# A change to a kernel

A Trainium2 kernel in raw Bass. Each change is traced through the code before it is run; then its result is given, and at the end why.

## The inputs

From the reference program:

~~~python
D_MODEL = 1024
BATCH = 1
SEQ = 1024
DEPTH = 1
DEC_BATCH = 1
DEC_SEQ = 32
PAST_LEN = 256
CHUNK = 64
HEAD_DIM = 64
H_A = 8
KV_A = 2
GROUP_A = H_A // KV_A
WINDOW = 128
WIN_CHUNKS = WINDOW // CHUNK
BAND = (WIN_CHUNKS + 1) * CHUNK
H_B = 8
SB_BLOCK = 128
N_BUCKETS = 32
MAX_DIST = 128
D_FF = ((8 * D_MODEL + 3 * 256 - 1) // (3 * 256)) * 256
W_QA = H_A * HEAD_DIM
W_KVA = KV_A * HEAD_DIM
W_B = H_B * HEAD_DIM
PROJ_SIZES = (W_QA, W_KVA, W_KVA, W_B, W_B, W_B, D_MODEL, D_MODEL)
PROJ_WIDTH = sum(PROJ_SIZES)
SCALE = 1.0 / math.sqrt(HEAD_DIM)
EPS = 1e-6
NEG = -1e30
kernel_name = 'hybrid_swa_sink_stickbreak_streaming_step'
_drawn_inputs = setup_inputs
def setup_inputs(seed: int = 0) -> dict:
    key = jax.random.key(seed)
    ks = jax.random.split(key, 20)
    f32 = jnp.float32
    nrm = lambda k, shape, s: jax.random.normal(k, shape, f32) * s
    gain = lambda k: 1.0 + nrm(k, (DEPTH, D_MODEL), 0.05)
    return {
        'x_prompt': nrm(ks[0], (BATCH, SEQ, D_MODEL), 1.0),
        'x_sample': nrm(ks[1], (DEC_BATCH, DEC_SEQ, D_MODEL), 1.0),
        'cache_swa_k': nrm(ks[2], (DEPTH, DEC_BATCH, WINDOW, KV_A, HEAD_DIM), 1.0),
        'cache_swa_v': nrm(ks[3], (DEPTH, DEC_BATCH, WINDOW, KV_A, HEAD_DIM), 1.0),
        'cache_sb_k': nrm(ks[4], (DEPTH, DEC_BATCH, PAST_LEN, H_B, HEAD_DIM), 1.0),
        'cache_sb_v': nrm(ks[5], (DEPTH, DEC_BATCH, PAST_LEN, H_B, HEAD_DIM), 1.0),
        'rel_bias': nrm(ks[6], (N_BUCKETS, H_A), 0.3),
        'attn_sink': nrm(ks[7], (DEPTH, H_A), 0.5),
        'norm_mix_pre': gain(ks[8]),
        'norm_mix_post': gain(ks[9]),
        'norm_ffn_pre': gain(ks[10]),
        'norm_ffn_post': gain(ks[11]),
        'w_in': nrm(ks[12], (DEPTH, D_MODEL, PROJ_WIDTH), D_MODEL ** -0.5),
        'w_branch_a': nrm(ks[13], (DEPTH, W_QA, D_MODEL), W_QA ** -0.5),
        'w_branch_b': nrm(ks[14], (DEPTH, W_B, D_MODEL), W_B ** -0.5),
        'w_out': nrm(ks[15], (DEPTH, D_MODEL, D_MODEL), D_MODEL ** -0.5),
        'w_gate_up': nrm(ks[16], (DEPTH, D_MODEL, 2 * D_FF), D_MODEL ** -0.5),
        'w_down': nrm(ks[17], (DEPTH, D_FF, D_MODEL), D_FF ** -0.5),
    }
def setup_inputs(seed=0):
    import zlib
    import numpy as np
    out = dict(_drawn_inputs(seed))
    spreads = {}
    factors = {'attn_sink': 64.0}
    for name, (base, spread) in spreads.items():
        noise = np.random.default_rng([zlib.crc32(name.encode()), seed]).standard_normal(out[name].shape)
        drawn = base * np.exp(spread * noise) if base else spread * noise
        out[name] = __import__('jax').numpy.asarray(drawn.astype(out[name].dtype))
    for name, factor in factors.items():
        out[name] = (out[name] * factor).astype(out[name].dtype)
    return out
~~~

## The kernel

This version passes the check below. Parts that the changes do not touch are left out, as marked.

~~~python
from contextlib import ExitStack
import math
import numpy as np
import concourse.bass as bass
from concourse import mybir
ACT = mybir.ActivationFunctionType
ALU = mybir.AluOpType
AX = mybir.AxisListType
F32 = mybir.dt.float32
F32R = mybir.dt.float32r
P = 128
D = 1024
SEQ = 1024
DEC = 32
# ... lines 15 to 17 left out
HD = 64
H_A, KV_A, H_B = 8, 2, 8
N_BUCKETS, MAX_DIST = 32, 128
D_FF = ((8 * D + 3 * 256 - 1) // (3 * 256)) * 256
# ... lines 22 to 24 left out
TOKENS = SEQ + DEC
NCH = 3
CW = TOKENS // NCH
KT = D // P
NBLK = SEQ // P
NT = NBLK + 1
ROWS = [P] * NBLK + [DEC]
REL = 384
HALF = 512
FT = D_FF // P
# ... lines 35 to 39 left out
CREDIT = 2
def past(count):
    return count + CREDIT
def chunk(c):
    return slice(c * CW, (c + 1) * CW)
def toks(t):
    return slice(t * P, t * P + ROWS[t])
def token_rows(prompt, sample, t):
    return prompt[0, toks(t), :] if t < NBLK else sample[0, :, :]
def build(nc, x_prompt, x_sample, cache_swa_k, cache_swa_v, cache_sb_k, cache_sb_v, rel_bias, attn_sink,
# ... lines 50 to 53 left out
    x1_dram = nc.dram_tensor("x1_scratch", [TOKENS, D], F32, kind="Internal").ap()
    gate_dram = nc.dram_tensor("gate_scratch", [2 * KT, P, TOKENS], F32, kind="Internal").ap()
    rel_dram = nc.dram_tensor("rel_scratch", [H_A, REL], F32, kind="Internal").ap()
    def sem(ctx, name):
        return ctx.enter_context(nc.semaphore(name))
    def sb(ctx, name, shape, dt=F32):
        return ctx.enter_context(nc.sbuf_tensor(name, shape, dt))
    def bank(ctx, name):
        return ctx.enter_context(nc.psum_tensor(name, [P, 512], F32))
    with ExitStack() as outer:
        ident = sb(outer, "ident", [P, P])
        epst = sb(outer, "epst", [P, 1])
        x_hi = sb(outer, "x_hi", [P, KT, TOKENS], F32R)
        x_lo = sb(outer, "x_lo", [P, KT, TOKENS], F32R)
        with ExitStack() as same:
            w_raw = sb(same, "w_raw", [P, 2, 3, KT, P])
        w_hi = sb(outer, "w_hi", [P, 3, KT, P], F32R)
        w_lo = sb(outer, "w_lo", [P, 3, KT, P], F32R)
# ... lines 72 to 74 left out
            xn = sb(same, "xn", [P, 2, D])
            junk = sb(same, "junk", [P, D])
            gain = sb(same, "gain", [P, D])
# ... lines 78 to 82 left out
        with ExitStack() as ctx:
# ... lines 84 to 87 left out
            stat = sb(ctx, "stat", [P, NT, 3])
            warm = sb(ctx, "warm", [P, 1])
            table_sb = sb(ctx, "table_sb", [N_BUCKETS, H_A])
            bias = sb(ctx, "bias", [P, H_A, 2 * P])
# ... lines 92 to 114 left out
            gain_loaded = sem(ctx, "gain_loaded")
# ... lines 116 to 119 left out
            squared = sem(ctx, "squared")
            rooted = sem(ctx, "rooted")
            inverted = sem(ctx, "inverted")
# ... lines 123 to 174 left out
            def _(sp):
                for mine in (kv_stored,):
                    sp.sem_inc(mine, CREDIT)
                def load(j, at):
                    sp.dma_start(w_raw[:, 1, SLOT[j], :, :], W[:, :, bass.ds(at, P)]).then_inc(raw_loaded[SLOT[j]], 16)
# ... lines 180 to 233 left out
            def _(pool):
                for mine in (lo_done,):
                    pool.sem_inc(mine, CREDIT)
                def lo(g, j):
                    pool.wait_ge(hi_done, past(g * NU + (j + 1)))
                    pool.tensor_tensor(w_lo[:, SLOT[j % NU], :, :], w_raw[:, 1, SLOT[j % NU], :, :], w_hi[:, SLOT[j % NU], :, :].bitcast(F32),
                                       ALU.subtract).then_inc(lo_done, 1)
                pool.memset(ident[:, :], 0.0).then_inc(zeroed, 1)
                pool.memset(epst[:, :], EPS).then_inc(ident_ready, 1)
                pool.wait_ge(zeroed, 1)
                pool.affine_select(out=ident[:, :], in_=ident[:, :], compare_op=ALU.not_equal, fill=1.0, base=0,
                                   pattern=[[-1, P]], channel_multiplier=1).then_inc(ident_ready, 1)
                lo(0, 0)
                pool.wait_ge(bias_loaded, 16)
                back = bias_back[:, :, :]
                pool.tensor_copy(bias[:, :, :], bass.AP(tensor=back.tensor, offset=back.offset + 2 * P - 1,
                                                        ap=[list(back.ap[0]), [2 * P, H_A], [-1, 2 * P]])).then_inc(bias_turned, 1)
                with pool.Fori(0, KV_A) as g:
                    for j in range(1, NU + 1):
                        lo(g, j)
            @block.scalar
            def _(act):
# ... lines 256 to 273 left out
                for t in range(NT + 1):
                    if t == 3:
                        hi(0, 0)
                    if t < NT:
# ... lines 278 to 281 left out
                        act.activation(junk[0:r, :], xtok[0:r, t % NX, :], ACT.Square,
                                       accum_out=stat[0:r, t, 0:1]).then_inc(squared, 1)
                        act.wait_ge(squared, t + 1)
                        act.activation(stat[0:r, t, 1:2], stat[0:r, t, 0:1], ACT.Sqrt, bias=epst[0:r, 0:1],
                                       scale=1.0 / D).then_inc(rooted, 1)
# ... lines 287 to 294 left out
                with act.Fori(0, KV_A) as g:
                    hi(g, 1)
                    hi(g, 2)
                    for j in range(NPROJ):
                        for c in range(NCH):
                            act.wait_ge(gemm_done, past(g * CH + (NCH * j + c + 1)))
                            for a in range(2):
                                if j < 2:
                                    dst, src = qs[0:HD, 2 * j + a, chunk(c)], gm[c][a * HD:(a + 1) * HD, 0:CW]
                                else:
                                    dst, src = kh[a * HD:(a + 1) * HD, chunk(c)], gm[c][0:HD, 0:CW]
# ... lines 306 to 310 left out
                    for i in range(NT + 1):
# ... lines 312 to 316 left out
                        if i >= 1:
                            for t in range(2):
# ... lines 319 to 321 left out
                                src = tb[s % 2][:, :].rearrange("p (n t) -> p n t", t=P)
# ... lines 323 to 334 left out
                        if i < NT:
                            for t in range(2):
# ... lines 337 to 339 left out
                                for a in range(2):
                                    act.activation(pr[0:q, b, a, cols(i)], lg[0:q, b, a, cols(i)], ACT.Exp,
                                                   bias=st[0:q, b, 1, a:a + 1], accum_out=st[0:q, b, 3, a:a + 1]).then_inc(exps, 1)
# ... lines 343 to 347 left out
            def _(pe):
# ... lines 349 to 455 left out
            def _(dve):
# ... lines 457 to 459 left out
                for t in range(NT + 1):
# ... lines 461 to 469 left out
                    if t >= 1:
                        for half in range(2):
# ... lines 472 to 474 left out
                            ks = slice(4 * half, 4 * half + 4)
# ... lines 476 to 536 left out
        with ExitStack() as ctx:
            NU = 5
# ... lines 539 to 556 left out
            gm = [bank(ctx, f"b_gm{n}") for n in range(NCH)]
            zb = [bank(ctx, f"b_zb{n}") for n in range(2)]
            tb = [bank(ctx, f"b_tb{n}") for n in range(2)]
            ob = bank(ctx, "b_ob")
            raw_loaded = [sem(ctx, f"b_raw_loaded{n}") for n in range(3)]
            hi_done = sem(ctx, "b_hi_done")
            lo_done = sem(ctx, "b_lo_done")
# ... lines 564 to 570 left out
            turned = sem(ctx, "b_turned")
# ... lines 572 to 582 left out
            block = ctx.enter_context(nc.Block())
            NIT = H_B // 2
# ... lines 585 to 606 left out
            def _(sp):
# ... lines 608 to 641 left out
            def _(pool):
                pool.sem_inc(masked, CREDIT)
                pool.sem_inc(lo_done, past(1))
                def lo(p, j):
                    pool.wait_ge(hi_done, past(p * NU + (j + 1)))
                    pool.tensor_tensor(w_lo[:, SLOT[j % NU], :, :], w_raw[:, 1, SLOT[j % NU], :, :], w_hi[:, SLOT[j % NU], :, :].bitcast(F32),
                                       ALU.subtract).then_inc(lo_done, 1)
                with pool.Fori(0, NIT) as p:
                    for j in range(1, NU):
                        lo(p, j)
                    for i in range(NT):
                        for a in range(2):
                            s, q = 2 * i + a, ROWS[i]
                            pool.wait_ge(z_read, past(p * NZ + piece(i, a, PIECES[i])))
                            pool.sem_inc(passed, 1)
                            for buf, slot, fill in ((fail, s % NF, 1.0), (wgt, s % NS, 0.0)):
                                diag = buf[0:q, slot, SEQ - q:SEQ]
                                pool.affine_select(out=diag, in_=diag, compare_op=ALU.is_gt, fill=fill, base=0,
                                                   pattern=[[-1, q]], channel_multiplier=1).then_inc(masked, 1)
                        if i == 6:
                            lo(p, NU)
            @block.scalar
            def _(act):
# ... lines 665 to 728 left out
            def _(pe):
# ... lines 730 to 834 left out
            def _(dve):
# ... lines 836 to 843 left out
                with dve.Fori(0, NIT) as p:
# ... lines 845 to 870 left out
                    for i in range(NT + 1):
                        if i >= 1:
                            q, b0 = ROWS[i - 1], blocks_of(i - 1)
                            dve.wait_ge(o_done, past(p * NT + (i - 1)))
                            for g in range(GROUPS[i - 1]):
                                for a in range(2):
                                    n = group(i - 1, a, g)
                                    dve.wait_ge(turned, past(p * NG + n + 1))
                                    src = tb[n % 2][:, :].rearrange("p (m t) -> p m t", t=P)
# ... lines 880 to 895 left out
        with ExitStack() as ctx:
# ... lines 897 to 899 left out
            raw = [w_raw[:, part, 2, :, :] for part in range(2)]
# ... lines 901 to 904 left out
            yb = [bank(ctx, f"m_yb{n}") for n in range(NCH)]
            raw_loaded = [sem(ctx, f"m_raw_loaded{n}") for n in range(2)]
# ... lines 907 to 910 left out
            hi_done = sem(ctx, "m_hi_done")
            lo_done = sem(ctx, "m_lo_done")
            y_done = sem(ctx, "m_y_done")
# ... lines 914 to 918 left out
            block = ctx.enter_context(nc.Block())
            U = 2
            NIT = KT // U
            UC = U * NCH
            @block.sync
            def _(sp):
                def load(it, j):
                    for b, w in enumerate((w_branch_a, w_branch_b)):
                        sp.dma_start(raw[j][:, b * HT:(b + 1) * HT, :], w[0].rearrange("(k p) n -> p k n", p=P)
                                     [:, :, bass.ds(it * (U * P) + j * P, P)]).then_inc(raw_loaded[j], 16)
                def load_gates(it, j):
                    for b in range(2):
                        sp.dma_start(gate[:, j, b, :], gate_dram[bass.ds(it * U + (b * KT + j), 1), :, :]
                                     .rearrange("o p t -> (o p) t")).then_inc(gate_loaded[j], 16)
                for j in range(U):
                    load(0, j)
                    load_gates(0, j)
                with sp.Fori(1, NIT) as it:
                    for j in range(U):
                        sp.wait_ge(lo_done, past(it * U + (j - U + 1)))
                        sp.sem_inc(passed, 1)
                        load(it, j)
                        sp.wait_ge(y_free, it * UC + j * NCH)
                        sp.sem_inc(passed, 1)
                        load_gates(it, j)
            @block.gpsimd
            def _(pool):
# ... lines 946 to 969 left out
            def _(act):
# ... lines 971 to 990 left out
                for c in range(NCH):
                    for k in range(KT):
                        act.activation(o_hi[:, k, chunk(c)], ot[:, k, chunk(c)], ACT.Copy).then_inc(o_hi_ready, 1)
# ... lines 994 to 998 left out
                with act.Fori(0, NIT - 1) as it:
                    merged(it, True)
                merged(NIT - 1, False)
            @block.tensor
            def _(pe):
                for mine in (y_done,):
                    pe.sem_inc(mine, CREDIT)
                with pe.Fori(0, NIT) as it:
                    for j in range(U):
                        pe.wait_ge(lo_done, past(it * U + (j + 1)))
                        for c in range(NCH):
                            pe.wait_ge(y_free, it * UC + (j * NCH + c + 1))
                            for y, ks in ((ya[c], range(HT)), (yb[c], range(HT, KT))):
                                for k in ks:
                                    if j == 0:
                                        pe.wait_ge(o_lo_ready, c * KT + k + 1)
                                    for n, (w, x) in enumerate(((w_hi, o_hi), (w_lo, o_hi), (w_hi, o_lo))):
                                        last = pe.matmul(y[:, 0:CW], w[:, j, k, :], x[:, k, chunk(c)],
                                                         start=(k == ks[0] and n == 0), stop=(k == ks[-1] and n == 2))
                            last.then_inc(y_done, 1)
            @block.vector
            def _(dve):
                for mine in (summed,):
                    dve.sem_inc(mine, CREDIT)
                dve.sem_inc(y_free, NCH)
                for c in range(NCH):
                    for k in range(KT):
                        dve.wait_ge(o_hi_ready, c * KT + k + 1)
                        dve.tensor_tensor(o_lo[:, k, chunk(c)], ot[:, k, chunk(c)], o_hi[:, k, chunk(c)].bitcast(F32),
                                          ALU.subtract).then_inc(o_lo_ready, 1)
                with dve.Fori(0, NIT) as it:
                    for j in range(U):
                        dve.wait_ge(gate_ready, past(it * U + (j + 1)))
                        for c in range(NCH):
                            r = j * NCH + c
                            dve.wait_ge(y_done, past(it * UC + (r + 1)))
                            dve.wait_ge(summed, past(it * UC + r))
                            dve.tensor_tensor(prod[:, r % 2, 0, :], ya[c][:, 0:CW], gate[:, j, 0, chunk(c)], ALU.mult)
                            dve.tensor_tensor(prod[:, r % 2, 1, :], yb[c][:, 0:CW], gate[:, j, 1, chunk(c)], ALU.mult).then_inc(y_free, 1)
                            dve.wait_ge(y_free, it * UC + (r + 1 + NCH))
# ... lines 1039 to 1066 stand in the diff
            xn_ready = sem(ctx, "o_xn_ready")
# ... lines 1068 to 1208 stand in the diff
            hi_done = sem(ctx, "f_hi_done")
            lo_done = sem(ctx, "f_lo_done")
            gu_done = sem(ctx, "f_gu_done")
            gu_free = sem(ctx, "f_gu_free")
            dn_done = sem(ctx, "f_dn_done")
            dn_free = sem(ctx, "f_dn_free")
            sig_ready = sem(ctx, "f_sig_ready")
            act_hi = sem(ctx, "f_act_hi")
            act_lo = sem(ctx, "f_act_lo")
            acc_zeroed = sem(ctx, "f_acc_zeroed")
            squared = sem(ctx, "f_squared")
            rooted = sem(ctx, "f_rooted")
            inverted = sem(ctx, "f_inverted")
            y_normed = sem(ctx, "f_y_normed")
            y_ready = sem(ctx, "f_y_ready")
            y_stored = [sem(ctx, f"f_y_stored{n}") for n in range(2)]
            passed = sem(ctx, "f_passed")
            block = ctx.enter_context(nc.Block())
# ... lines 1227 to 1243 stand in the diff
                            sp.wait_ge(y_ready, t - 1)
                        sp.dma_start(x1[0:ROWS[t], t % 2, :], x1_dram[toks(t), :]).then_inc(x1_loaded[t % 2], 16)
                    if t >= 1:
                        sp.wait_ge(y_ready, t)
                        sp.dma_start(token_rows(y_prompt, y_sample, t - 1), yn[0:ROWS[t - 1], (t - 1) % 2, :]
                                     ).then_inc(y_stored[(t - 1) % 2], 16)
                for n in range(2):
                    sp.wait_ge(y_stored[n], 16 * len(range(n, NT, 2)))
            @block.gpsimd
            def _(pool):
                for mine in (lo_done, act_lo):
                    pool.sem_inc(mine, CREDIT)
                def lo(it, j):
                    pool.wait_ge(hi_done, past(it * NU + (j + 1)))
                    pool.tensor_tensor(w_lo[:, j % 3, :, :].rearrange("p k n -> p (k n)"), raw[:, j % 2, :], w_hi[:, j % 3, :, :].rearrange("p k n -> p (k n)").bitcast(F32),
                                       ALU.subtract).then_inc(lo_done, 1)
                def act_parts(it, f):
                    for c in range(NCH):
                        pool.wait_ge(act_hi, past(it * (G * NCH) + (f * NCH + c + 1)))
                        pool.tensor_tensor(a_lo[:, f, chunk(c)], af[:, c, :], a_hi[:, f, chunk(c)].bitcast(F32),
                                           ALU.subtract).then_inc(act_lo, 1)
                def step(it, ahead):
                    lo(it, 1)
                    lo(it, 2)
                    act_parts(it, 0)
                    lo(it, 3)
                    lo(it, 4)
                    lo(it, 5)
                    act_parts(it, 1)
# ... lines 1273 to 1278 stand in the diff
                step(NIT - 1, False)
                for t, r in enumerate(ROWS):
                    pool.wait_ge(y_normed, t + 1)
                    pool.wait_ge(x1_loaded[t % 2], 16 * (t // 2 + 1))
                    pool.tensor_tensor(yn[0:r, t % 2, :], yn[0:r, t % 2, :], x1[0:r, t % 2, :], ALU.add).then_inc(y_ready, 1)
            @block.scalar
            def _(act):
                for mine in (hi_done, sig_ready, act_hi):
                    act.sem_inc(mine, CREDIT)
                def hi(it, j):
                    act.wait_ge(raw_loaded[j % 2], it * (16 * NU // 2) + 16 * (j // 2 + 1))
                    if j in (1, 2):
                        act.wait_ge(dn_done, past(it * DN))
                    elif j == 0:
                        act.wait_ge(gu_done, past(it * GU))
                    else:
                        act.wait_ge(gu_done, past(it * GU + (j - 2) * NCH))
                    act.activation(w_hi[:, j % 3, :, :].rearrange("p k n -> p (k n)"), raw[:, j % 2, :], ACT.Copy).then_inc(hi_done, 1)
                def gate(it, f):
                    for c in range(NCH):
                        act.wait_ge(gu_done, past(it * GU + (2 * f * NCH + c + 1)))
                        act.activation(sig[:, c, :], gm[c][:, 0:CW], ACT.Sigmoid).then_inc(sig_ready, 1)
                def act_parts(it, f):
                    for c in range(NCH):
                        act.wait_ge(gu_free, it * GU + (NCH + (2 * f + 1) * NCH + c + 1))
                        act.activation(a_hi[:, f, chunk(c)], af[:, c, :], ACT.Copy).then_inc(act_hi, 1)
                def step(it, ahead):
                    hi(it, 1)
                    gate(it, 0)
                    hi(it, 2)
                    act_parts(it, 0)
                    hi(it, 3)
                    gate(it, 1)
                    hi(it, 4)
                    hi(it, 5)
# ... lines 1314 to 1320 stand in the diff
                for t, r in enumerate(ROWS):
                    act.wait_ge(dn_free, 3 + (NIT - 1) * DN + 2 * (t + 1))
                    if t:
                        act.wait_ge(squared, t)
                    act.activation(junk[0:r, :], yacc[0:r, t, :], ACT.Square, accum_out=stat[0:r, t, 0:1]).then_inc(squared, 1)
                    act.wait_ge(squared, t + 1)
                    act.activation(stat[0:r, t, 1:2], stat[0:r, t, 0:1], ACT.Sqrt, bias=epst[0:r, 0:1],
# ... lines 1328 to 1362 stand in the diff
                            dve.wait_ge(sig_ready, past(it * (G * NCH) + (f * NCH + c + 1)))
                            dve.tensor_tensor(silu[:, c, :], gm[c][:, 0:CW], sig[:, c, :], ALU.mult).then_inc(gu_free, 1)
                        for c in range(NCH):
                            r = (2 * f + 1) * NCH + c
                            dve.wait_ge(gu_done, past(it * GU + (r + 1)))
                            dve.wait_ge(gu_free, it * GU + (NCH + r))
                            dve.wait_ge(act_lo, past(it * (G * NCH) + (f * NCH + c + 1 - NCH if f else 0)))
                            dve.tensor_tensor(af[:, c, :], gm[c][:, 0:CW], silu[:, c, :], ALU.mult).then_inc(gu_free, 1)
                def accumulate(it, t):
                    r = ROWS[t]
                    for half in range(2):
                        b = 2 * t + half
                        cols = slice(half * HALF, (half + 1) * HALF)
                        dve.wait_ge(dn_done, past(it * DN + (b + 1)))
                        dve.tensor_tensor(yacc[0:r, t, cols], dn[b % 3][0:r, :], yacc[0:r, t, cols], ALU.add).then_inc(dn_free, 1)
                dve.wait_ge(acc_zeroed, 1)
                with dve.Fori(0, NIT - 1) as it:
                    activations(it)
                    dve.wait_ge(dn_free, it * DN + 3)
                    for t in range(NT):
                        accumulate(it, t)
                activations(NIT - 1)
                dve.wait_ge(dn_free, (NIT - 1) * DN + 3)
                dve.wait_ge(gain_loaded, 16)
                for t in range(NT + 1):
                    if t < NT:
                        accumulate(NIT - 1, t)
                    if t >= 1:
                        r, b = ROWS[t - 1], (t - 1) % 2
                        dve.wait_ge(rooted, t)
                        dve.reciprocal(stat[0:r, t - 1, 2:3], stat[0:r, t - 1, 1:2]).then_inc(inverted, 1)
                        dve.wait_ge(inverted, t)
                        if t >= 3:
                            dve.wait_ge(y_stored[b], 16 * ((t - 1) // 2))
                        dve.scalar_tensor_tensor(yn[0:r, b, :], yacc[0:r, t - 1, :], stat[0:r, t - 1, 2:3], gain[0:r, :],
                                                 ALU.mult, ALU.mult).then_inc(y_normed, 1)
def bucket_onehot():
    rel = 127 - np.arange(REL)
    half, exact = N_BUCKETS // 2, N_BUCKETS // 4
# ... lines 1402 to 1407 left out
_INS = ["x_prompt", "x_sample", "cache_swa_k", "cache_swa_v", "cache_sb_k", "cache_sb_v", "rel_bias", "attn_sink",
# ... lines 1409 to 1423 left out
~~~

## The check

Each version is built for the chip and then run in the instruction-level simulator with its race detector on. The run must end, and the outputs must be finite and agree with the reference within bounds. A version can fail by a data race, a semaphore race, a deadlock, NaN or inf, wrong values, a read of memory that it has not written, or a refusal by the build. The simulator fills memory that was never written with NaN and refuses most reads of bytes that still belong to an earlier tile.

## Change 1, to the kernel above

~~~diff
--- before.py
+++ after.py
@@ -1039,28 +1039,47 @@
                             dve.wait_ge(part_lo, past(it * UC + (r - 1)))
                             dve.tensor_tensor(mrg[:, r % 2, :], prod[:, r % 2, 0, :], prod[:, r % 2, 1, :], ALU.add).then_inc(summed, 1)
         with ExitStack() as ctx:
-            wo_hi = sb(ctx, "o_w_hi", [P, KT, D], F32R)
-            wo_lo = sb(ctx, "o_w_lo", [P, KT, D], F32R)
-            raw = sb(ctx, "o_raw", [P, 3, D])
+            G = 2
+            NU = 3 * G
+            NIT = FT // G
+            GU = 2 * G * NCH
+            DN = 2 * NT
+            with ExitStack() as same:
+                wo_hi = sb(same, "o_w_hi", [P, KT, D], F32R)
+                wo_lo = sb(same, "o_w_lo", [P, KT, D], F32R)
+            a_hi = sb(ctx, "f_a_hi", [P, G, TOKENS], F32R)
+            a_lo = sb(ctx, "f_a_lo", [P, G, TOKENS], F32R)
+            sig = sb(ctx, "f_sig", [P, NCH, CW])
+            silu = sb(ctx, "f_silu", [P, NCH, CW])
+            af = sb(ctx, "f_af", [P, NCH, CW])
+            yacc = sb(ctx, "f_yacc", [P, NT, D])
+            raw = sb(ctx, "f_raw", [P, 2, D])
+            o_raw = [w_raw[:, part, slot, :, :].rearrange("p k n -> p (k n)") for slot in (1, 2) for part in range(2)]
+            NR = len(o_raw)
             g_post = sb(ctx, "o_g_post", [P, D])
             g_pre = sb(ctx, "o_g_pre", [P, D])
+            gain = g_post
             xr = sb(ctx, "o_xr", [P, 2, D])
             x1 = sb(ctx, "o_x1", [P, 2, D])
             xn = sb(ctx, "o_xn", [P, 2, D])
+            yn = xn
             junk = sb(ctx, "o_junk", [P, D])
-            stat = sb(ctx, "o_stat", [P, NT, 8])
+            o_stat = sb(ctx, "o_stat", [P, NT, 8])
+            stat = sb(ctx, "f_stat", [P, NT, 3])
             yb = [[bank(ctx, f"o_y{n}{h}") for h in range(2)] for n in range(3)]
             tb = [bank(ctx, f"o_tb{n}") for n in range(2)]
-            raw_loaded = [sem(ctx, f"o_raw_loaded{n}") for n in range(3)]
+            gm = [yb[0][0], yb[0][1], yb[1][0]]
+            dn = [yb[1][1], yb[2][0], yb[2][1]]
+            o_raw_loaded = [sem(ctx, f"o_raw_loaded{n}") for n in range(NR)]
             gains_loaded = sem(ctx, "o_gains_loaded")
             xr_loaded = [sem(ctx, f"o_xr_loaded{n}") for n in range(2)]
-            hi_done = sem(ctx, "o_hi_done")
-            lo_done = sem(ctx, "o_lo_done")
+            o_hi_done = sem(ctx, "o_hi_done")
+            o_lo_done = sem(ctx, "o_lo_done")
             y_done = sem(ctx, "o_y_done")
-            squared = sem(ctx, "o_squared")
+            o_squared = sem(ctx, "o_squared")
             added = sem(ctx, "o_added")
-            rooted = sem(ctx, "o_rooted")
-            inverted = sem(ctx, "o_inverted")
+            o_rooted = sem(ctx, "o_rooted")
+            o_inverted = sem(ctx, "o_inverted")
             mix_normed = sem(ctx, "o_mix_normed")
             x1_ready = sem(ctx, "o_x1_ready")
             x1_stored = [sem(ctx, f"o_x1_stored{n}") for n in range(2)]
@@ -1068,141 +1087,6 @@
             turned = sem(ctx, "o_turned")
             h_hi = sem(ctx, "o_h_hi")
             h_lo = sem(ctx, "o_h_lo")
-            block = ctx.enter_context(nc.Block())
-            @block.sync
-            def _(sp):
-                for k in range(KT):
-                    if k >= 3:
-                        sp.wait_ge(lo_done, k - 2)
-                    sp.dma_start(raw[:, k % 3, :], w_out[0, k * P:(k + 1) * P, :]).then_inc(raw_loaded[k % 3], 16)
-                sp.dma_start(g_post[:, :], norm_mix_post[0:1, :].to_broadcast([P, D])).then_inc(gains_loaded, 16)
-                sp.dma_start(g_pre[:, :], norm_ffn_pre[0:1, :].to_broadcast([P, D])).then_inc(gains_loaded, 16)
-                for t in range(NT + 1):
-                    if t < NT:
-                        if t >= 2:
-                            sp.wait_ge(x1_ready, t - 1)
-                        sp.dma_start(xr[0:ROWS[t], t % 2, :], token_rows(x_prompt, x_sample, t)).then_inc(xr_loaded[t % 2], 16)
-                    if t >= 1:
-                        sp.wait_ge(x1_ready, t)
-                        sp.dma_start(x1_dram[toks(t - 1), :], x1[0:ROWS[t - 1], (t - 1) % 2, :]).then_inc(x1_stored[(t - 1) % 2], 16)
-                for n in range(2):
-                    sp.wait_ge(x1_stored[n], 16 * len(range(n, NT, 2)))
-            @block.scalar
-            def _(act):
-                for k in range(KT):
-                    act.wait_ge(raw_loaded[k % 3], 16 * (k // 3 + 1))
-                    act.activation(wo_hi[:, k, :], raw[:, k % 3, :], ACT.Copy).then_inc(hi_done, 1)
-                for t in range(NT + 1):
-                    if t >= 1:
-                        for half in range(2):
-                            n = 2 * (t - 1) + half
-                            act.wait_ge(turned, n + 1)
-                            act.activation(x_hi[:, 4 * half:4 * half + 4, toks(t - 1)],
-                                           tb[half][:, :].rearrange("p (k t) -> p k t", t=P)[:, :, 0:ROWS[t - 1]],
-                                           ACT.Copy).then_inc(h_hi, 1)
-                    if t < NT:
-                        r = ROWS[t]
-                        act.wait_ge(y_done, t + 1)
-                        for half in range(2):
-                            act.activation(junk[0:r, half * HALF:(half + 1) * HALF], yb[t % 3][half][0:r, :], ACT.Square,
-                                           accum_out=stat[0:r, t, half:half + 1]).then_inc(squared, 1)
-                        act.wait_ge(added, t + 1)
-                        act.activation(stat[0:r, t, 3:4], stat[0:r, t, 2:3], ACT.Sqrt, bias=epst[0:r, 0:1],
-                                       scale=1.0 / D).then_inc(rooted, 1)
-                        act.wait_ge(x1_ready, t + 1)
-                        act.wait_ge(squared, 3 * t + 2)
-                        act.activation(junk[0:r, :], x1[0:r, t % 2, :], ACT.Square,
-                                       accum_out=stat[0:r, t, 5:6]).then_inc(squared, 1)
-                        act.wait_ge(squared, 3 * t + 3)
-                        act.activation(stat[0:r, t, 6:7], stat[0:r, t, 5:6], ACT.Sqrt, bias=epst[0:r, 0:1],
-                                       scale=1.0 / D).then_inc(rooted, 1)
-            @block.tensor
-            def _(pe):
-                for t in range(NT + 1):
-                    if t < NT:
-                        r = ROWS[t]
-                        if t >= 3:
-                            pe.wait_ge(mix_normed, t - 2)
-                        for k in range(KT):
-                            pe.wait_ge(lo_done, k + 1)
-                            for half in range(2):
-                                cols = slice(half * HALF, (half + 1) * HALF)
-                                for n, (x, w) in enumerate(((x_hi, wo_hi), (x_hi, wo_lo), (x_lo, wo_hi))):
-                                    last = pe.matmul(yb[t % 3][half][0:r, :], x[:, k, toks(t)], w[:, k, cols],
-                                                     start=(k == 0 and n == 0), stop=(k == KT - 1 and n == 2))
-                        last.then_inc(y_done, 1)
-                    if t >= 1:
-                        r = ROWS[t - 1]
-                        pe.wait_ge(xn_ready, t)
-                        for half in range(2):
-                            n = 2 * (t - 1) + half
-                            if n >= 2:
-                                pe.wait_ge(h_lo, n - 1)
-                            for m in range(4):
-                                k = 4 * half + m
-                                last = pe.transpose(tb[half][:, m * P:m * P + r], xn[0:r, (t - 1) % 2, k * P:(k + 1) * P],
-                                                    ident[0:r, 0:r])
-                            last.then_inc(turned, 1)
-            @block.vector
-            def _(dve):
-                for k in range(KT):
-                    dve.wait_ge(hi_done, k + 1)
-                    dve.tensor_tensor(wo_lo[:, k, :], raw[:, k % 3, :], wo_hi[:, k, :].bitcast(F32), ALU.subtract).then_inc(lo_done, 1)
-                dve.wait_ge(gains_loaded, 32)
-                for t in range(NT + 1):
-                    if t >= 1:
-                        for half in range(2):
-                            n = 2 * (t - 1) + half
-                            ks = slice(4 * half, 4 * half + 4)
-                            dve.wait_ge(h_hi, n + 1)
-                            dve.tensor_tensor(x_lo[:, ks, toks(t - 1)],
-                                              tb[half][:, :].rearrange("p (k t) -> p k t", t=P)[:, :, 0:ROWS[t - 1]],
-                                              x_hi[:, ks, toks(t - 1)].bitcast(F32), ALU.subtract).then_inc(h_lo, 1)
-                    if t < NT:
-                        r = ROWS[t]
-                        dve.wait_ge(squared, 3 * t + 2)
-                        dve.tensor_tensor(stat[0:r, t, 2:3], stat[0:r, t, 0:1], stat[0:r, t, 1:2], ALU.add).then_inc(added, 1)
-                        dve.wait_ge(rooted, 2 * t + 1)
-                        dve.reciprocal(stat[0:r, t, 4:5], stat[0:r, t, 3:4]).then_inc(inverted, 1)
-                        dve.wait_ge(inverted, 2 * t + 1)
-                        if t >= 2:
-                            dve.wait_ge(x1_stored[t % 2], 16 * (t // 2))
-                            dve.wait_ge(squared, 3 * (t - 1))
-                        for half in range(2):
-                            cols = slice(half * HALF, (half + 1) * HALF)
-                            last = dve.scalar_tensor_tensor(x1[0:r, t % 2, cols], yb[t % 3][half][0:r, :], stat[0:r, t, 4:5],
-                                                            g_post[0:r, cols], ALU.mult, ALU.mult)
-                        last.then_inc(mix_normed, 1)
-                        dve.wait_ge(mix_normed, t + 1)
-                        dve.wait_ge(xr_loaded[t % 2], 16 * (t // 2 + 1))
-                        dve.tensor_tensor(x1[0:r, t % 2, :], x1[0:r, t % 2, :], xr[0:r, t % 2, :], ALU.add).then_inc(x1_ready, 1)
-                        dve.wait_ge(rooted, 2 * t + 2)
-                        dve.reciprocal(stat[0:r, t, 7:8], stat[0:r, t, 6:7]).then_inc(inverted, 1)
-                        dve.wait_ge(inverted, 2 * t + 2)
-                        if t >= 2:
-                            dve.wait_ge(turned, 2 * (t - 1))
-                        dve.scalar_tensor_tensor(xn[0:r, t % 2, :], x1[0:r, t % 2, :], stat[0:r, t, 7:8], g_pre[0:r, :],
-                                                 ALU.mult, ALU.mult).then_inc(xn_ready, 1)
-        with ExitStack() as ctx:
-            G = 2
-            NU = 3 * G
-            NIT = FT // G
-            GU = 2 * G * NCH
-            DN = 2 * NT
-            raw = sb(ctx, "f_raw", [P, 2, D])
-            a_hi = sb(ctx, "f_a_hi", [P, G, TOKENS], F32R)
-            a_lo = sb(ctx, "f_a_lo", [P, G, TOKENS], F32R)
-            sig = sb(ctx, "f_sig", [P, NCH, CW])
-            silu = sb(ctx, "f_silu", [P, NCH, CW])
-            af = sb(ctx, "f_af", [P, NCH, CW])
-            yacc = sb(ctx, "f_yacc", [P, NT, D])
-            gain = sb(ctx, "f_gain", [P, D])
-            x1 = sb(ctx, "f_x1", [P, 2, D])
-            yn = sb(ctx, "f_yn", [P, 2, D])
-            junk = sb(ctx, "f_junk", [P, D])
-            stat = sb(ctx, "f_stat", [P, NT, 3])
-            gm = [bank(ctx, f"f_gm{n}") for n in range(NCH)]
-            dn = [bank(ctx, f"f_dn{n}") for n in range(3)]
             raw_loaded = [sem(ctx, f"f_raw_loaded{n}") for n in range(2)]
             gain_loaded = sem(ctx, "f_gain_loaded")
             x1_loaded = [sem(ctx, f"f_x1_loaded{n}") for n in range(2)]
@@ -1227,17 +1111,41 @@
             WGU = w_gate_up[0].rearrange("(k p) n -> p k n", p=P)
             @block.sync
             def _(sp):
-                sp.dma_start(gain[:, :], norm_ffn_post[0:1, :].to_broadcast([P, D])).then_inc(gain_loaded, 16)
-                with sp.Fori(0, NIT) as it:
-                    for j in range(NU):
+                def load(it, j):
+                    if j < 2 * G:
+                        src = WGU[:, :, bass.ds(it * (G * P) + (j // 2 * P + j % 2 * D_FF), P)]
+                        sp.dma_start(raw[:, j % 2, :].rearrange("p (k n) -> p k n", n=P), src).then_inc(raw_loaded[j % 2], 16)
+                    else:
+                        src = w_down[0, bass.ds(it * (G * P) + (j - 2 * G) * P, P), :]
+                        sp.dma_start(raw[:, j % 2, :], src).then_inc(raw_loaded[j % 2], 16)
+                def loads(it, ahead):
+                    for j in range(2, NU + 2 if ahead else NU):
                         sp.wait_ge(lo_done, past(it * NU + (j - 1)))
                         sp.sem_inc(passed, 1)
-                        if j < 2 * G:
-                            src = WGU[:, :, bass.ds(it * (G * P) + (j // 2 * P + j % 2 * D_FF), P)]
-                            sp.dma_start(raw[:, j % 2, :].rearrange("p (k n) -> p k n", n=P), src).then_inc(raw_loaded[j % 2], 16)
-                        else:
-                            src = w_down[0, bass.ds(it * (G * P) + (j - 2 * G) * P, P), :]
-                            sp.dma_start(raw[:, j % 2, :], src).then_inc(raw_loaded[j % 2], 16)
+                        load(it + j // NU, j % NU)
+                for k in range(KT):
+                    if k >= NR:
+                        sp.wait_ge(o_lo_done, k - NR + 1)
+                    sp.dma_start(o_raw[k % NR], w_out[0, k * P:(k + 1) * P, :]).then_inc(o_raw_loaded[k % NR], 16)
+                sp.dma_start(g_post[:, :], norm_mix_post[0:1, :].to_broadcast([P, D])).then_inc(gains_loaded, 16)
+                sp.dma_start(g_pre[:, :], norm_ffn_pre[0:1, :].to_broadcast([P, D])).then_inc(gains_loaded, 16)
+                load(0, 0)
+                load(0, 1)
+                for t in range(NT + 1):
+                    if t < NT:
+                        if t >= 2:
+                            sp.wait_ge(x1_ready, t - 1)
+                        sp.dma_start(xr[0:ROWS[t], t % 2, :], token_rows(x_prompt, x_sample, t)).then_inc(xr_loaded[t % 2], 16)
+                    if t >= 1:
+                        sp.wait_ge(x1_ready, t)
+                        sp.dma_start(x1_dram[toks(t - 1), :], x1[0:ROWS[t - 1], (t - 1) % 2, :]).then_inc(x1_stored[(t - 1) % 2], 16)
+                for n in range(2):
+                    sp.wait_ge(x1_stored[n], 16 * len(range(n, NT, 2)))
+                sp.wait_ge(mix_normed, NT)
+                sp.dma_start(gain[:, :], norm_ffn_post[0:1, :].to_broadcast([P, D])).then_inc(gain_loaded, 16)
+                with sp.Fori(0, NIT - 1) as it:
+                    loads(it, True)
+                loads(NIT - 1, False)
                 for t in range(NT + 1):
                     if t < NT:
                         if t >= 2:
@@ -1273,6 +1181,7 @@
                     if ahead:
                         lo(it + 1, 0)
                 lo(0, 0)
+                pool.wait_ge(y_done, NT)
                 pool.memset(yacc[:, :, :], 0.0).then_inc(acc_zeroed, 1)
                 with pool.Fori(0, NIT - 1) as it:
                     step(it, True)
@@ -1314,7 +1223,35 @@
                     act_parts(it, 1)
                     if ahead:
                         hi(it + 1, 0)
+                for k in range(KT):
+                    act.wait_ge(o_raw_loaded[k % NR], 16 * (k // NR + 1))
+                    act.activation(wo_hi[:, k, :], o_raw[k % NR], ACT.Copy).then_inc(o_hi_done, 1)
                 hi(0, 0)
+                for t in range(NT + 1):
+                    if t >= 1:
+                        for half in range(2):
+                            n = 2 * (t - 1) + half
+                            act.wait_ge(turned, n + 1)
+                            act.activation(x_hi[:, 4 * half:4 * half + 4, toks(t - 1)],
+                                           tb[half][:, :].rearrange("p (k t) -> p k t", t=P)[:, :, 0:ROWS[t - 1]],
+                                           ACT.Copy).then_inc(h_hi, 1)
+                    if t < NT:
+                        r = ROWS[t]
+                        act.wait_ge(y_done, t + 1)
+                        for half in range(2):
+                            act.activation(junk[0:r, half * HALF:(half + 1) * HALF], yb[t % 3][half][0:r, :], ACT.Square,
+                                           accum_out=o_stat[0:r, t, half:half + 1]).then_inc(o_squared, 1)
+                        act.wait_ge(added, t + 1)
+                        act.activation(o_stat[0:r, t, 3:4], o_stat[0:r, t, 2:3], ACT.Sqrt, bias=epst[0:r, 0:1],
+                                       scale=1.0 / D).then_inc(o_rooted, 1)
+                        act.wait_ge(x1_ready, t + 1)
+                        act.wait_ge(o_squared, 3 * t + 2)
+                        act.activation(junk[0:r, :], x1[0:r, t % 2, :], ACT.Square,
+                                       accum_out=o_stat[0:r, t, 5:6]).then_inc(o_squared, 1)
+                        act.wait_ge(o_squared, 3 * t + 3)
+                        act.activation(o_stat[0:r, t, 6:7], o_stat[0:r, t, 5:6], ACT.Sqrt, bias=epst[0:r, 0:1],
+                                       scale=1.0 / D).then_inc(o_rooted, 1)
+                act.wait_ge(o_lo_done, KT)
                 with act.Fori(0, NIT - 1) as it:
                     step(it, True)
                 step(NIT - 1, False)
@@ -1328,35 +1265,116 @@
                                    scale=1.0 / D).then_inc(rooted, 1)
             @block.tensor
             def _(pe):
-                for mine in (gu_done, dn_done):
-                    pe.sem_inc(mine, CREDIT)
-                with pe.Fori(0, NIT) as it:
-                    for j in range(2 * G):
+                def gate_up(it, j, c):
+                    if c == 0:
                         pe.wait_ge(lo_done, past(it * NU + (j + 1)))
-                        for c in range(NCH):
-                            pe.wait_ge(gu_free, it * GU + (j * NCH + c + 1))
-                            for k in range(KT):
-                                for n, (w, x) in enumerate(((w_hi, x_hi), (w_lo, x_hi), (w_hi, x_lo))):
-                                    last = pe.matmul(gm[c][:, 0:CW], w[:, j % 3, k, :], x[:, k, chunk(c)],
-                                                     start=(k == 0 and n == 0), stop=(k == KT - 1 and n == 2))
-                            last.then_inc(gu_done, 1)
+                    if isinstance(it, int) and it == 0 and j == 0:
+                        pe.wait_ge(h_lo, 2 * -(-(c + 1) * CW // P))
+                    pe.wait_ge(gu_free, it * GU + (j * NCH + c + 1))
+                    for k in range(KT):
+                        for n, (w, x) in enumerate(((w_hi, x_hi), (w_lo, x_hi), (w_hi, x_lo))):
+                            last = pe.matmul(gm[c][:, 0:CW], w[:, j % 3, k, :], x[:, k, chunk(c)],
+                                             start=(k == 0 and n == 0), stop=(k == KT - 1 and n == 2))
+                    last.then_inc(gu_done, 1)
+                def down(it):
                     pe.wait_ge(lo_done, past(it * NU + NU))
                     for t, r in enumerate(ROWS):
                         pe.wait_ge(act_lo, past(it * (G * NCH) + ((G - 1) * NCH + (t * P + r - 1) // CW + 1)))
                         for half in range(2):
                             b = 2 * t + half
-                            cols = slice(half * HALF, (half + 1) * HALF)
                             pe.wait_ge(dn_free, it * DN + (b + 1))
                             for f in range(G):
                                 s = (2 * G + f) % 3
                                 for n, (a, w) in enumerate(((a_hi, w_hi), (a_hi, w_lo), (a_lo, w_hi))):
-                                    last = pe.matmul(dn[b % 3][0:r, :], a[:, f, toks(t)], w[:, s, 4 * half:4 * half + 4, :].rearrange("p k n -> p (k n)"),
+                                    last = pe.matmul(dn[b % 3][0:r, :], a[:, f, toks(t)],
+                                                     w[:, s, 4 * half:4 * half + 4, :].rearrange("p k n -> p (k n)"),
                                                      start=(f == 0 and n == 0), stop=(f == G - 1 and n == 2))
                             last.then_inc(dn_done, 1)
+                def step(it, ahead):
+                    for r in range(2, GU):
+                        gate_up(it, r // NCH, r % NCH)
+                    down(it)
+                    if ahead:
+                        gate_up(it + 1, 0, 0)
+                        gate_up(it + 1, 0, 1)
+                for mine in (gu_done, dn_done):
+                    pe.sem_inc(mine, CREDIT)
+                for t in range(NT + 1):
+                    if t < NT:
+                        r = ROWS[t]
+                        if t >= 3:
+                            pe.wait_ge(mix_normed, t - 2)
+                        for k in range(KT):
+                            pe.wait_ge(o_lo_done, k + 1)
+                            for half in range(2):
+                                cols = slice(half * HALF, (half + 1) * HALF)
+                                for n, (x, w) in enumerate(((x_hi, wo_hi), (x_hi, wo_lo), (x_lo, wo_hi))):
+                                    last = pe.matmul(yb[t % 3][half][0:r, :], x[:, k, toks(t)], w[:, k, cols],
+                                                     start=(k == 0 and n == 0), stop=(k == KT - 1 and n == 2))
+                        last.then_inc(y_done, 1)
+                    if t == NT:
+                        pe.wait_ge(mix_normed, NT - 1)
+                        for c in range(2):
+                            gate_up(0, 0, c)
+                    if t >= 1:
+                        r = ROWS[t - 1]
+                        pe.wait_ge(xn_ready, t)
+                        for half in range(2):
+                            n = 2 * (t - 1) + half
+                            if n >= 2:
+                                pe.wait_ge(h_lo, n - 1)
+                            for m in range(4):
+                                k = 4 * half + m
+                                last = pe.transpose(tb[half][:, m * P:m * P + r], xn[0:r, (t - 1) % 2, k * P:(k + 1) * P],
+                                                    ident[0:r, 0:r])
+                            last.then_inc(turned, 1)
+                pe.wait_ge(h_lo, 2 * NT)
+                pe.wait_ge(mix_normed, NT)
+                with pe.Fori(0, NIT - 1) as it:
+                    step(it, True)
+                step(NIT - 1, False)
             @block.vector
             def _(dve):
                 dve.sem_inc(gu_free, NCH)
                 dve.sem_inc(dn_free, 3)
+                for k in range(KT):
+                    dve.wait_ge(o_hi_done, k + 1)
+                    dve.tensor_tensor(wo_lo[:, k, :], o_raw[k % NR], wo_hi[:, k, :].bitcast(F32), ALU.subtract).then_inc(o_lo_done, 1)
+                dve.wait_ge(gains_loaded, 32)
+                for t in range(NT + 1):
+                    if t >= 1:
+                        for half in range(2):
+                            n = 2 * (t - 1) + half
+                            ks = slice(4 * half, 4 * half + 4)
+                            dve.wait_ge(h_hi, n + 1)
+                            dve.tensor_tensor(x_lo[:, ks, toks(t - 1)],
+                                              tb[half][:, :].rearrange("p (k t) -> p k t", t=P)[:, :, 0:ROWS[t - 1]],
+                                              x_hi[:, ks, toks(t - 1)].bitcast(F32), ALU.subtract).then_inc(h_lo, 1)
+                    if t < NT:
+                        r = ROWS[t]
+                        dve.wait_ge(o_squared, 3 * t + 2)
+                        dve.tensor_tensor(o_stat[0:r, t, 2:3], o_stat[0:r, t, 0:1], o_stat[0:r, t, 1:2], ALU.add).then_inc(added, 1)
+                        dve.wait_ge(o_rooted, 2 * t + 1)
+                        dve.reciprocal(o_stat[0:r, t, 4:5], o_stat[0:r, t, 3:4]).then_inc(o_inverted, 1)
+                        dve.wait_ge(o_inverted, 2 * t + 1)
+                        if t >= 2:
+                            dve.wait_ge(x1_stored[t % 2], 16 * (t // 2))
+                            dve.wait_ge(o_squared, 3 * (t - 1))
+                        for half in range(2):
+                            cols = slice(half * HALF, (half + 1) * HALF)
+                            last = dve.scalar_tensor_tensor(x1[0:r, t % 2, cols], yb[t % 3][half][0:r, :], o_stat[0:r, t, 4:5],
+                                                            g_post[0:r, cols], ALU.mult, ALU.mult)
+                        last.then_inc(mix_normed, 1)
+                        dve.wait_ge(mix_normed, t + 1)
+                        dve.wait_ge(xr_loaded[t % 2], 16 * (t // 2 + 1))
+                        dve.tensor_tensor(x1[0:r, t % 2, :], x1[0:r, t % 2, :], xr[0:r, t % 2, :], ALU.add).then_inc(x1_ready, 1)
+                        dve.wait_ge(o_rooted, 2 * t + 2)
+                        dve.reciprocal(o_stat[0:r, t, 7:8], o_stat[0:r, t, 6:7]).then_inc(o_inverted, 1)
+                        dve.wait_ge(o_inverted, 2 * t + 2)
+                        if t >= 2:
+                            dve.wait_ge(turned, 2 * (t - 1))
+                        dve.scalar_tensor_tensor(xn[0:r, t % 2, :], x1[0:r, t % 2, :], o_stat[0:r, t, 7:8], g_pre[0:r, :],
+                                                 ALU.mult, ALU.mult).then_inc(xn_ready, 1)
                 def activations(it):
                     for f in range(G):
                         for c in range(NCH):
~~~

### Trace

1. The diff in order.
 - Allocation: the o and f contexts merge. `wo_hi`/`wo_lo` go into a closed stack `same`; `a_hi`, `a_lo`, `sig`, `silu`, `af`, `yacc` and `raw` follow. `o_raw` is four views of `w_raw` slots 1 and 2. `gain = g_post`, `yn = xn`, `x1` and `junk` are shared, `o_stat` is split from `stat`, and `gm`/`dn` are views of `yb`.
 - Semaphores: the o-stage ones whose names clash with the f stage's get an `o_` prefix, and `o_raw_loaded` has four.
 - The separate o block is removed, along with the block boundary between the stages.
 - sync: `load`, `loads`, the o-stage DMAs, two early loads, and a late `gain` load.
 - gpsimd: `pool.wait_ge(y_done, NT)` before the memset.
 - scalar: the o stage surrounds `hi(0, 0)`, then `o_lo_done` is awaited.
 - tensor: `gate_up`, `down`, `step`, with two gate products pulled ahead.
 - vector: the o stage comes before `activations`.

2. Space per partition. `wo_hi` + `wo_lo` = 65536 bytes. Over them lie `a_hi`, `a_lo` (8448 each), three buffers of 4224, and `yacc` 36864: 66432 in all. `raw` therefore begins past `wo_lo`. The rest is 8192 (raw) + 8192 (gains) + 24576 (xr, x1, xn) + 4096 + 288 + 108, about 111900. The old o context took 65536 + 12288 + 8192 + 24576 + 4096 + 288 = 114976, so the peak does not grow. PSUM holds 6 + 2 banks.

3. Does `yacc` get zeroed while `wo_hi`/`wo_lo` are still read? `yacc` spans 29568 to 66432, over both. Pool awaits `y_done` 9, raised by the last projection matmul of t=8. The Trainium skill (TensorE page) says matmuls start and complete in program order, so all reads have finished. Scalar and Vector writes of `wo_*` precede through `o_hi_done`, `o_lo_done` and PE. Closed by `pool.wait_ge(y_done, NT)`.

4. Do `sig`, `silu`, `af`, `a_hi` and `a_lo` meet `wo_hi` too early? The first `sig` write needs `gu_done` 3, raised by `gate_up(0, 0, 0)`, which PE issues at t=9 after every projection matmul. `silu` follows `sig_ready`, `af` follows that, `a_hi` follows `gu_free`, and `a_lo` follows `act_hi`. Each is behind PE's last read.

5. `o_raw`. `w_raw` is 24576 bytes and its stack closes before `w_hi` and `w_lo` of 12288 each, so part 0 is `w_hi` and part 1 is `w_lo`. `o_raw` uses slots 1 and 2 only; `hi(0, 0)` and `lo(0, 0)` write slot 0 of each. For k=4 the load awaits `o_lo_done` 1, for k=7 it awaits 4: the Vector read of the previous holder, which itself follows the scalar copy. Waits 16 and 32 fit two loads per semaphore. `hi(0, 1)` overwrites slot 1 after `act.wait_ge(o_lo_done, KT)`, and `lo(0, 1)` follows `hi_done` 4. No overlap is left.

6. Early loads. `load(0, 0)` and `load(0, 1)` fill fresh `raw` slots. `loads(0)` at j=2 awaits `lo_done` 2+1=3, meaning `lo(0, 0)` is done with slot 0; j=6 awaits 7, `lo` of j=4, then loads (1,0) into slot 0; j=7 awaits 8 and fills slot 1. NIT is 11; iteration 10 takes j=2..5, so loads total 66. `raw_loaded` gets 48 per iteration per slot, matching `it * (16 * NU // 2)`.

7. Banks. Projection t=6 uses `yb[0]`, t=7 `yb[1]`, t=8 `yb[2]`. At t=9 PE awaits `mix_normed` 8 and writes `gm[0]`, `gm[1]` = `yb[0]`. Are the scalar squares on `yb[0]` covered? `mix_normed` for t follows `o_squared` 3t+2, so yes. `gm[2]`=`yb[1][0]` and all `dn` banks, `yb[2]` included, are written only after `mix_normed` 9.

8. Does `gate_up(0, 0, c)` read finished `x_hi`/`x_lo`? c=0 covers tokens 0..351, wait 2*3=6, hence blocks 0..2 (to 383). c=1 reaches 703, wait 2*6=12, blocks 0..5 (to 767). Scalar and Vector still write tokens 896 and up, which are disjoint. c=2 runs in the loop, behind `h_lo` 18. The `isinstance` test is false for a register `it`, yet that wait already stands before the loop.

9. Can the t=9 waits deadlock? `mix_normed` 8 needs scalar at t=7, which needs `turned` 14, issued by PE at t=7. `h_lo` 12 needs blocks up to 5. `lo_done` 3 needs `hi(0, 0)`, placed before scalar's token loop and fed by sync after only `o_lo_done` 4. Pool runs `lo(0, 0)` before its `y_done` wait. Nothing depends on the last transposes.

10. Steady loop. `step` runs r=2..11, `down`, then r=0 and 1 of it+1. For it=0, `gate_up(1, 0, 0)` awaits `gu_free` 13: 3 initial plus ten, the tenth being the read of r=9, the last user of `gm[0]`. It awaits `lo_done` 9, and `hi(1, 0)` before it needs `gu_done` 14, twelve products already issued. Slot 0 was last read by j=3, so it is free. `down` uses slots 1 and 2; `hi(1, 1)` and `hi(1, 2)` await `dn_done` 20. With it=9 PE prepares iteration 10, and `step(10, False)` ends with 132 products. Counts agree, and each counter is raised by one engine in order.

11. Shared buffers. Is `g_post` overwritten while read? Its last reader raises `mix_normed` 9, awaited by sync before the `gain` DMA, and `gain_loaded` is awaited before use. The reload into `x1` follows all `x1_stored` waits and the final `lo_done` waits, which descend through `gu_free` and scalar order from the last `x1` reads. `yn` writes follow `dn_done`, beyond the `xn` transposes. For `junk`, the last o write is awaited as `o_squared` 27. DRAM `x1_dram` is read after its stores completed.

12. Operands: copies and subtractions keep their engines; Pool touches only SBUF; `o_raw` views have 1024 contiguous fp32. Start-up credits still precede their engines' other increments.

13. The riskiest new access is the early gate product into `yb[0]` reading partly finished `x_hi`/`x_lo`; `pe.wait_ge(mix_normed, NT - 1)` and `pe.wait_ge(h_lo, 2 * -(-(c + 1) * CW // P))` close it. The next is the memset over `wo_*`, closed by `y_done`. No fault was found, so a pass is forecast.

Verdict before the run: it passes the check (chance of passing: 87 in 100).

### Result

The version passed the check.

## Why change 1 passed

A near version deadlocked:

~~~text
DeadlockException: Deadlock detected!
simulate(): machine quiescent with 45 timeline(s) still parked — deadlock:
  core 0 I-5567: parked on SemWait { wait: SyncWait { sync_type: semaphore, id: 220, ant_name: Some("f_lo_done"), wait_mode: sem_ge_reg, wait_value: None, wait_reg: Some("SP_tmp_5564") }, receive_overhead_ns: 0 }
  core 0 I-5679: parked on SemWait { wait: SyncWait { sync_type: semaphore, id: 219, ant_name: Some("f_hi_done"), wait_mode: sem_ge_reg, wait_value: None, wait_reg: Some("Pool_tmp_5676") }, receive_overhead_ns: 35 }
[cut]
~~~

From that version to this one:

~~~diff
--- before.py
+++ after.py
@@ -1336,4 +1336,6 @@
             @block.vector
             def _(dve):
+                dve.sem_inc(gu_free, NCH)
+                dve.sem_inc(dn_free, 3)
                 for k in range(KT):
                     dve.wait_ge(o_hi_done, k + 1)
@@ -1374,6 +1376,4 @@
                         dve.scalar_tensor_tensor(xn[0:r, t % 2, :], x1[0:r, t % 2, :], o_stat[0:r, t, 7:8], g_pre[0:r, :],
                                                  ALU.mult, ALU.mult).then_inc(xn_ready, 1)
-                dve.sem_inc(gu_free, NCH)
-                dve.sem_inc(dn_free, 3)
                 def activations(it):
                     for f in range(G):
~~~

The tightest place is the tensor queue at t=9. It runs `gate_up(0, 0, c)` before the last transposes, and `gate_up` contains `pe.wait_ge(gu_free, it * GU + (j * NCH + c + 1))`, so it needs `gu_free` 1 and 2. Only Vector raises that semaphore. Vector's o stage ends with `dve.wait_ge(h_hi, n + 1)` for 17 and 18. Those need Scalar past `act.wait_ge(turned, n + 1)`, and `turned` 17 comes from the transposes behind the gate products.

`dve.sem_inc(gu_free, NCH)` as Vector's first line breaks this ring: `gu_free` is 3 before any o-stage wait.

The near version gave the credit after Vector's token loop. By the code, Tensor then waits for `gu_free` 1, Scalar for `turned` 17 and Vector for `h_hi` 17. The printed message names two likely followers. Pool is parked on `f_hi_done`, likely in `lo(0, 1)` for 4, since Scalar never reaches `hi(0, 1)`. SP is parked on `f_lo_done`, likely at j=3 for 4, since only `lo(0, 0)` has run. The three members of the ring are not in the printed part. The rule comes from the code: each queue runs in order, so a credit cannot stand behind a wait that depends on what its consumer issues only after waiting for that credit.

The trace in hindsight. The forecast was right, but the decisive wait was not tested. Step 9 checked `mix_normed` 8, `h_lo` 12 and `lo_done` 3 at t=9 and left out `gu_free` 1 and 2. Its "Nothing depends on the last transposes" is false: Scalar awaits `turned` 17 and 18, Vector awaits `h_hi` 17 and 18, and Tensor awaits `h_lo` 18 before its loop. Step 12's "Start-up credits still precede their engines' other increments" is true, but does not show that the credit precedes Vector's o-stage waits. The recounts in steps 2 to 8, 10 and 11 hold, including 66 loads, `gu_free` 13 and 132 products. The pass settles the early gate products and the shared buffers for the simulator; no chip run is shown.

To carry over. When two stages are merged into one block and a consumer's first product is pulled ahead, list every wait inside the moved helper, start-up credits included, and check that the engine giving each credit does so before any wait that depends on what that consumer issues after waiting for the credit.
